# A change to a kernel

A Trainium2 kernel in raw Bass. Each change is traced through the code before it is run; then its result is given, and at the end why.

## The inputs

From the reference program:

~~~python
D_MODEL = 1024
BATCH = 1
SEQ = 1024
DEPTH = 2
DEC_BATCH = 8
DEC_SEQ = 4
PAST_LEN = 2048
PAGE_SIZE = 128
N_MIXERS = 4
GROUP_W = D_MODEL // N_MIXERS
HEAD_DIM = 64
N_HEADS = GROUP_W // HEAD_DIM
CONV_W = 3
DIL_PAIRS = ((128, 1), (512, 4), (2048, 16))
DIL_BLOCK = 128
MAX_WINDOW = 2048
DSA_TOPK = 256
DSA_QBLOCK = 128
IDX_HEADS = 4
IDX_DIM = 32
CHUNK = 128
GMLP_GROUPS = 4
ROPE_THETA = 500000.0
ROPE_FRAC = 4
D_FF = -(-8 * D_MODEL // (3 * 256)) * 256
EPS = 1e-6
SPLIT_SIZES = (GROUP_W,) * 9 + (IDX_HEADS * IDX_DIM, IDX_DIM, IDX_HEADS) + (GROUP_W,) * 2
PROJ_COLS = sum(SPLIT_SIZES)
ATTN_SCALE = HEAD_DIM ** -0.5
kernel_name = "hymba_conv_dilated_dsa_gmlp_step"
_drawn_inputs = setup_inputs
def setup_inputs(seed: int = 0) -> dict:
    key = jax.random.key(seed)
    ks = jax.random.split(key, 24)
    n_pages = PAST_LEN // PAGE_SIZE
    n_pool = (5 * DEC_BATCH * n_pages) // 4
    wb = min(MAX_WINDOW, PAST_LEN)
    def nrm(k, shape, s=1.0):
        return s * jax.random.normal(k, shape, jnp.float32)
    perm = jax.random.permutation(ks[8], n_pool)
    page_table = perm[:DEC_BATCH * n_pages].reshape(DEC_BATCH, n_pages).astype(jnp.int32)
    return {
        "x_prompt": nrm(ks[0], (BATCH, SEQ, D_MODEL)),
        "x_sample": nrm(ks[1], (DEC_BATCH, DEC_SEQ, D_MODEL)),
        "cache_conv_a": nrm(ks[2], (DEPTH, DEC_BATCH, CONV_W - 1, GROUP_W)),
        "cache_k_b": nrm(ks[3], (DEPTH, DEC_BATCH, wb, N_HEADS, HEAD_DIM)),
        "cache_v_b": nrm(ks[4], (DEPTH, DEC_BATCH, wb, N_HEADS, HEAD_DIM)),
        "cache_k_c": nrm(ks[5], (DEPTH, n_pool, PAGE_SIZE, N_HEADS, HEAD_DIM)),
        "cache_v_c": nrm(ks[6], (DEPTH, n_pool, PAGE_SIZE, N_HEADS, HEAD_DIM)),
        "cache_kidx_c": nrm(ks[7], (DEPTH, n_pool, PAGE_SIZE, IDX_DIM)),
        "page_table": page_table,
        "w_in": nrm(ks[9], (DEPTH, D_MODEL, PROJ_COLS), D_MODEL ** -0.5),
        "conv_w_a": nrm(ks[10], (DEPTH, CONV_W, GROUP_W), 0.5),
        "ln_g_d": 1.0 + nrm(ks[11], (DEPTH, GROUP_W), 0.05),
        "ln_b_d": nrm(ks[12], (DEPTH, GROUP_W), 0.02),
        "w_s_d": nrm(ks[13], (DEPTH, GMLP_GROUPS, CHUNK, CHUNK), CHUNK ** -0.5),
        "b_s_d": 1.0 + nrm(ks[14], (DEPTH, GMLP_GROUPS, CHUNK), 0.1),
        "w_o": nrm(ks[15], (DEPTH, D_MODEL, D_MODEL), D_MODEL ** -0.5),
        "w_gate": nrm(ks[16], (DEPTH, D_MODEL, D_FF), D_MODEL ** -0.5),
        "w_up": nrm(ks[17], (DEPTH, D_MODEL, D_FF), D_MODEL ** -0.5),
        "w_down": nrm(ks[18], (DEPTH, D_FF, D_MODEL), D_FF ** -0.5),
        "g_pre_mix": 1.0 + nrm(ks[19], (DEPTH, D_MODEL), 0.05),
        "g_post_mix": 1.0 + nrm(ks[20], (DEPTH, D_MODEL), 0.05),
        "g_pre_ffn": 1.0 + nrm(ks[21], (DEPTH, D_MODEL), 0.05),
        "g_post_ffn": 1.0 + nrm(ks[22], (DEPTH, D_MODEL), 0.05),
    }
def setup_inputs(seed=0):
    import zlib
    import numpy as np
    out = dict(_drawn_inputs(seed))
    spreads = {}
    factors = {'ln_b_d': 2.872}
    for name, (base, spread) in spreads.items():
        noise = np.random.default_rng([zlib.crc32(name.encode()), seed]).standard_normal(out[name].shape)
        drawn = base * np.exp(spread * noise) if base else spread * noise
        out[name] = __import__('jax').numpy.asarray(drawn.astype(out[name].dtype))
    for name, factor in factors.items():
        out[name] = (out[name] * factor).astype(out[name].dtype)
    return out
~~~

## The kernel

This version passes the check below. Parts that the changes do not touch are left out, as marked.

~~~python
from contextlib import ExitStack, contextmanager
import numpy as np
import concourse.bass as bass
from concourse import mybir
ALU = mybir.AluOpType
ACT = mybir.ActivationFunctionType
AX = mybir.AxisListType
F32 = mybir.dt.float32
BF16 = mybir.dt.bfloat16
I32 = mybir.dt.int32
F32R = mybir.dt.float32r
P = 128
D = 1024
DEPTH = 2
SEQ = 1024
# ... lines 16 to 20 left out
GW = 256
# ... lines 22 to 32 left out
KC = D // P
FC = FF // P
NS = DB * DT
TILES = SEQ // P + 1
PT = SEQ // P
T = SEQ + NS
TH = T // 3
NBANK = 8
C_AH, C_AB, C_AC, C_BQ, C_BK, C_BV, C_CQ, C_CK, C_CV = (i * GW for i in range(9))
C_IX = 9 * GW
IXW = IXH * IXD + IXD + IXH
C_DU = C_IX + IXW
C_DV = C_DU + GW
PROJ = C_DV + GW
# ... lines 47 to 50 left out
BLOCKS = [[(C_IX, IXW)], [(C_CV, GW)], [(C_CQ, GW)], [(C_CK, GW)], [(C_DV, GW)], [(C_AH, P), (C_AC, P)], [(C_AH + P, P), (C_AC + P, P)],
          [(C_BQ, GW)], [(C_BK, GW)], [(C_BV, GW)], [(C_AB, GW)], [(C_DU, GW)]]
KIN = PAST // 512 * DB * P
PAGES_AT = 170720
EARLY_END = PAGES_AT + 4 * (KIN + 2 * KC * GW + P + NS + P + NS + 4 * len(SLOTS))
SBUF_END = 229344
def tok(n):
    return P if n < PT else NS
def cols(n):
    return slice(n * P, n * P + tok(n))
# ... lines 61 to 65 left out
def constants():
# ... lines 67 to 88 left out
    out["sum_heads"] = (row[:, None] % NS == r[None, :]).astype(np.float32)
    out["rep_rows"] = (r[:, None] == (hb * DT + ht)[None, :]).astype(np.float32)
    half_head = (row[:, None, None] // 16 % 2 == np.arange(2)[None, :, None]) & (hh[:, None, None] == np.arange(GW)[None, None, :] // HD)
    out["half_head"] = half_head.astype(np.float32).reshape(P, 2 * GW)
# ... lines 93 to 103 left out
    pos[:PT] = np.arange(SEQ).reshape(PT, P)
    pos[PT, :NS] = PAST + t
# ... lines 106 to 117 left out
def program(nc, io):
    nc.disable_value_cache = True
    with ExitStack() as es:
# ... lines 121 to 123 left out
        def sb(name, shape, dt=F32, stack=es):
            return stack.enter_context(nc.sbuf_tensor(name, shape, dt))
# ... lines 126 to 139 left out
        c.sb = sb
        c.ps = es.enter_context(nc.psum_tensor("ps", [P, NBANK, 512], F32))
# ... lines 142 to 151 left out
        c.hT = nc.alloc_sbuf_tensor_at("hT", [P, KC, T], F32, offset=c.act_at)
# ... lines 153 to 171 left out
def load_x(c, st):
    nc, io, ps, xT, hT = c.nc, c.io, c.ps, c.xT, c.hT
# ... lines 174 to 178 left out
    sb = lambda n, shape, dt=F32: c.sb(n, shape, dt, stack=st)
# ... lines 180 to 189 left out
    with nc.Block() as block:
        @block.sync
        def _(sp):
# ... lines 193 to 195 left out
            for n in range(TILES):
                src = io["x_prompt"][0, n * P:n * P + P, :] if n < PT else io["x_sample"].rearrange("b t d -> (b t) d")
# ... lines 198 to 249 left out
        def _(act):
            def keep(*tiles):
                for n in tiles:
                    act.wait_ge(turned, 2 * n + 2)
                    act.activation(xT[:, 4:8, cols(n)], ps[:, (2 * n + 1) % NB_TURN, :].rearrange("p (k t) -> p k t", k=4)[:, :, 0:tok(n)],
                                   ACT.Copy).then_inc(kept_act, 1)
# ... lines 256 to 278 left out
        def _(dve):
            def keep(*tiles):
                for n in tiles:
                    dve.wait_ge(turned, 2 * n + 1)
                    dve.tensor_copy(xT[:, 0:4, cols(n)], ps[:, 2 * n % NB_TURN, :].rearrange("p (k t) -> p k t", k=4)[:, :, 0:tok(n)]).then_inc(kept_dve, 1)
            def first_h(p_):
# ... lines 285 to 289 left out
                for k in range(KC):
                    dve.scalar_tensor_tensor(out=hT[:, k, at(p_)], in0=xT[:, k, at(p_)], scalar=g[:, k:k + 1], in1=r,
# ... lines 292 to 307 left out
def store_y(c, sem, st):
# ... lines 309 to 314 left out
    ps = c.ps
    with nc.Block() as block:
        @block.sync
        def _(sp):
            for n in range(TILES):
# ... lines 320 to 322 left out
                dst = io["y_prompt"][0, n * P:n * P + m, :] if n < PT else io["y_sample"].rearrange("b t d -> (b t) d")
# ... lines 324 to 332 left out
        def _(pe):
            for n in range(TILES):
                m = tok(n)
                for half in range(2):
                    if n >= NY:
                        pe.wait_ge(kept_act if half else kept_dve, n - NY + 1)
                    for q in range(4):
                        k = 4 * half + q
                        ins = pe.transpose(ps[:m, (2 * n + half) % NBANK, q * P:(q + 1) * P], xT[:, k, cols(n)], c.ident[:, :])
                    ins.then_inc(turned, 1)
        @block.scalar
        def _(act):
            for n in range(TILES):
# ... lines 346 to 349 left out
                act.activation(yt[:m, n % NY, 512:1024], ps[:m, (2 * n + 1) % NBANK, :], ACT.Copy).then_inc(kept_act, 1)
# ... lines 351 to 360 left out
def mixer_buffers(c, st):
    def sb(name, shape, dt=F32):
        return c.sb(name, shape, dt, stack=st)
# ... lines 364 to 367 left out
    c.v = {"b": sb("v_b", [P, TILES, GW]), "c": sb("v_c", [P, TILES, GW])}
    c.chunk = {"b": 2, "c": 4}
    c.wi = sb("wi", [P, TILES, IXH])
    c.mask_c = sb("mask_c", [P, P * PT * (PT + 1) // 2], BF16)
    c.mask_s = sb("mask_s", [NS, PAST + NS], BF16)
    c.vn = sb("vn", [P, TILES, GW])
# ... lines 374 to 377 left out
def early_buffers(c, sem):
    at = [PAGES_AT]
    def place(name, shape):
        t = c.nc.alloc_sbuf_tensor_at(name, shape, F32, offset=at[0])
        at[0] += 4 * int(np.prod(shape[1:]))
        return t
    c.ki_in = place("ki_in", [P, PAST // 512, DB, P])
    c.W = place("w_in_slots", [P, 2, KC, GW])
    c.causal, c.new_ok = place("causal", [P, P]), place("new_ok", [NS, NS])
    c.rep_heads, c.sum_heads = place("rep_heads", [NS, P]), place("sum_heads", [P, NS])
    c.bounds = place("count_bounds", [P, 4, len(SLOTS)])
    assert at[0] == EARLY_END
    c.w_in = [sem(f"w_in{i}") for i in range(2)]
    c.ki_sem, c.const_in = [sem(f"ki_in{ch}") for ch in range(PAST // 512)], sem("ix_const_in")
    c.early_sems = [*c.w_in, *c.ki_sem, c.const_in]
    c.wo_raw = c.nc.alloc_sbuf_tensor_at("wo_raw", [P, KC, D], F32, offset=c.m_at + 8 * KC * T + 4 * KC * D)
    c.wo_in = [sem(f"wo_in{k}") for k in range(KC)]
def load_columns(c, sp, g, l):
    w_all, o = c.io["w_in"][l].rearrange("(k p) n -> p k n", p=P), 0
    for a, w in BLOCKS[g]:
        sp.dma_start(c.W[:, g % 2, :, o:o + w], w_all[:, :, a:a + w]).then_inc(c.w_in[g % 2], 16)
        o += w
def load_index_constants(c, sp):
    for dst, name in ((c.causal[:, :], "causal"), (c.rep_heads[:, :], "rep_heads"), (c.sum_heads[:, :], "sum_heads"), (c.new_ok[:, :], "new_ok"),
                      (c.bounds[:, :, :].rearrange("p q r -> p (q r)"), "count_bounds")):
        sp.dma_start(dst, c.io[name]).then_inc(c.const_in, 16)
def load_output_rows(c, sp, k):
    sp.dma_start(c.wo_raw[:, k, :], c.io["w_o"][c.l][k * P:(k + 1) * P, :]).then_inc(c.wo_in[k], 16)
def gather_index_page(c, pool, i, rows):
    page_keys = c.io["cache_kidx_c"].rearrange("l g (j c) d -> (l g j) (c d)", c=4)
    ch, b = i // DB, i % DB
    e = b * (PAST // 512) + ch
    pool.indirect_dma_start(c.ki_in[:, ch, b, :], None, page_keys,
                            bass.IndirectOffsetOnAxis(ap=rows[:, e:e + 1], axis=0)).then_inc(c.ki_sem[ch], 16)
def mask_at(n):
    return slice(P * n * (n + 1) // 2, P * (n + 1) * (n + 2) // 2)
def mix_in(c, st):
    nc, io, ps, hT, l = c.nc, c.io, c.ps, c.hT, c.l
    sb = lambda name, shape, dt=F32: c.sb(name, shape, dt, stack=st)
    s = c.layer_sem
    W = c.W
# ... lines 419 to 424 stand in the diff
    score = {n: sb(f"score_{n}", [P, (n + 1) * P])[:, :] for n in range(TOPK // P, PT)}
    score["s"] = c.acT.rearrange("p k t -> p (k t)")[:NS, 0:NKS]
    junk = {x: c.mask_s[:, :] if x == "s" else c.mask_c[:, mask_at(x)] for x in score}
    causal, rep_heads, sum_heads, new_ok, bounds = c.causal, c.rep_heads, c.sum_heads, c.new_ok, c.bounds
    w_cols = sb("wi_col", [P, 1])
    late_v, late_e = c.vn[:, :, :].rearrange("p n t -> p (n t)"), c.ext_p[:, :, :].rearrange("p k t -> p (k t)")
    relu = late_v[:, 0:2048].rearrange("p (h t) -> p h t", h=IXH)
    ixz = late_v[:, 0:1024].rearrange("p (b t) -> p b t", b=DB)
    ixf, R = late_v[:, 1024:1152], late_v[:, 1152:1664]
    qi4 = late_v[:NS, 1664:2176].rearrange("p (h r d) -> p h r d", h=IXH, r=4)
    qi_tok = late_v[:NS, 2176:2304]
    ki4 = late_e[:, 0:NSTAGE * P].rearrange("p (e r d) -> p e r d", e=NSTAGE, r=4)
    ki_t = late_e[:, 0:1024].rearrange("p (b t) -> p b t", b=DB)
    own = late_e[:, 1024:2048].rearrange("p (b t) -> p b t", b=DB)
    late_k = c.ki_in[:, :, :, :].rearrange("p a b t -> p (a b t)")
    at_k = [0]
    def of_pages(rows, n):
        at_k[0] += n
        return late_k[:rows, at_k[0] - n:at_k[0]]
    equal = of_pages(P, NKS // 2).bitcast(BF16)
    ln_g, ln_b = of_pages(P, GW), of_pages(P, GW)
    cw = of_pages(P, 6).rearrange("p (k i) -> p k i", k=2)
    buf = of_pages(2 * DB, GW)
    NST = 2 + 2 * DB
    state, state_t = of_pages(P, 2 * NST).rearrange("p (k i) -> p k i", k=2), of_pages(NST, GW)
    ws, wT = (of_pages(P, 4 * P).rearrange("p (g t) -> p g t", g=4) for _ in range(2))
    w4 = of_pages(NS, 4 * NS).rearrange("p (g t) -> p g t", g=4)
    b_pair = of_pages(2, 4 * P).rearrange("p (k n t) -> p k n t", k=2, n=2)
    of_half = of_pages(2, P)
    tril, rep_step, own_step = of_pages(P, P), of_pages(DT, NS), of_pages(NS, NS)
    assert at_k[0] <= PAST // 512 * DB * P
    by_dve, by_act = SLOTS[:N_COUNTED], SLOTS[N_COUNTED:]
    ND, NSL = N_COUNTED, len(SLOTS)
    at = {x: slice(j, j + 1) for j, x in enumerate(SLOTS)}
    rows = {x: NS if x == "s" else P for x in SLOTS}
    count, sign, bound, exact = (sb(f"sel_{n}", [P, NSL]) for n in ("count", "sign", "bound", "exact"))
# ... lines 461 to 466 stand in the diff
    staged_out = [s(f"staged_out{i}") for i in range(NSTAGE)]
    v_out = s("v_out")
    mv_set, mv_done, ln_rooted, ln_inv, ln_1, ln_2, ln_done, stats_done = (
        s(f"ln_{n}") for n in ("set", "mv", "rooted", "inv", "1", "2", "done", "stats_done"))
    heads_done, relud, relu_used = s("ix_heads"), s("ix_relu"), s("ix_relu_used")
    names = ("zeroed", "qi4", "ixq_turned", "ixf", "ixz", "w_col", "ki_turned", "ki_copied", "s_heads", "s_relu", "s_sum",
             "s_kept", "step", "cand", "counted", "ended", "unsigned", "sel", "united", "mask")
    q = {n: s(f"ix_{n}") for n in names}
    buf_turned, buf_set, ws_turned, ws_masked, w4_made, w4_masked, gated, gate_kept = (
        s(f"side_{n}") for n in ("buf_turned", "buf_set", "ws_turned", "ws_masked", "w4_made", "w4_masked", "gated", "gate_kept"))
    tap, state_set, state_turned, state_copied, state_out = (s(f"conv_{n}") for n in ("tap", "state_set", "state_turned", "state_copied", "state_out"))
    blocks = BLOCKS
    IX, CV, CQ, CK, DV, A0, A1, BQ, BK, BV, AB, DU = range(len(blocks))
    ROWS = (IX, CV, CQ, CK, DV, BQ, BK, BV)
    loads, at_w = [], [0, 0]
    for g, parts in enumerate(blocks):
        at_w[g % 2] += 16 * len(parts)
        loads.append(at_w[g % 2])
    units = []
    for g in range(len(blocks)):
        units += [(g, n, 0) for n in range(TILES)] if g in ROWS else [(g, e, th) for e in range(2) for th in range(3)]
    NU = len(units)
    first = {g: min(i for i, u in enumerate(units) if u[0] == g) for g in range(len(blocks))}
    block_end = [max(i for i, u in enumerate(units) if u[0] == g) + 1 for g in range(len(blocks))]
    roping = [i for i, (g, n, _) in enumerate(units) if g in (IX, CQ, CK, BQ, BK)]
    rope_at = {i: r for r, i in enumerate(roping)}
    NTP = len(roping)
    TURN_LAG = 4
    chunks = [(n, a, min(512, (n + 1) * P - a)) for n in range(TOPK // P, PT) for a in range(0, (n + 1) * P, 512)]
    HC = PAST // 512
    NCONST, NLATE = 16 * 6, 16 * 12
    CHUNK_AT = TILES
    SAMPLE_AT = CHUNK_AT + len(chunks)
    SPREAD_AT = SAMPLE_AT + 2 * HC + 3
    BITS = 31
    CONST_AT, LN_AT, TAP_AT, GATE_AT = first[A0], first[A0] + 1, first[BQ] + 1, first[BK]
    NGATE = PT // 2 + 1
    jobs = [("step", j) for j in range(BITS)] + [("end", 0)] + [("mask", j) for j in range(len(MASKED))]
    cost = {"step": lambda j: 5400, "end": lambda j: 8000, "mask": lambda j: 1000 + 5.6 * (NKS if MASKED[j] == "s" else (MASKED[j] + 1) * P)}
# ... lines 506 to 512 stand in the diff
    of_dve = [g in (AB, DU) or g in (A0, A1) and n == 1 for g, n, _ in units]
    def wait_freed(eng, i):
        eng.wait_ge(freed_dve if of_dve[i] else freed_act, sum(of_dve[j] == of_dve[i] for j in range(i + 1)))
    def staged(r, e):
        return sum(units[roping[x]][0] in (IX, CK, BK) for x in range(r) if x % NSTAGE == e)
    def kv_rows(name, n):
        if n < PT:
            return io["p_" + name][l][0].rearrange("s h d -> s (h d)")[n * P:(n + 1) * P]
        return io["s_" + name][l].rearrange("b t h d -> (b t) (h d)")
    def kidx_rows(n):
        return io["p_kidx_c"][l][0][n * P:(n + 1) * P] if n < PT else io["s_kidx_c"][l].rearrange("b t d -> (b t) d")
    with nc.Block() as block:
        @block.sync
        def _(sp):
            sp.dma_start(late_e[:, 1024:2048], io["own_col"]).then_inc(in_, 16)
            nv = 0
            for i, (g, n, _) in enumerate(units):
                m = tok(n)
                if g in (CV, BV):
                    wait_freed(sp, i)
                    sp.dma_start(kv_rows("v_c" if g == CV else "v_b", n), c.v["c" if g == CV else "b"][:m, n, :]).then_inc(v_out, 16)
                    nv += 1
                if i in rope_at:
                    r = rope_at[i]
                    sp.wait_ge(roped, r + 1)
                    if g == IX:
                        sp.dma_start(kidx_rows(n), stage[:m, r % NSTAGE, 4 * IXD:5 * IXD]).then_inc(staged_out[r % NSTAGE], 16)
                    elif g in (CK, BK):
                        sp.dma_start(kv_rows("k_c" if g == CK else "k_b", n), stage[:m, r % NSTAGE, :]).then_inc(staged_out[r % NSTAGE], 16)
                if i + 1 == block_end[g] and g + 2 < len(blocks):
                    sp.wait_ge(proj_done, i + 1)
                    load_columns(c, sp, g + 2, l)
                if i == SPREAD_AT:
                    sp.wait_ge(q["ki_turned"], HC)
                    sp.dma_start(ln_g, io["ln_g_d"][l].rearrange("(o n) -> o n", o=1).to_broadcast([P, GW])).then_inc(late_in, 16)
                    sp.dma_start(ln_b, io["ln_b_d"][l].rearrange("(o n) -> o n", o=1).to_broadcast([P, GW])).then_inc(late_in, 16)
                    for k in range(2):
                        sp.dma_start(cw[:, k, :], io["conv_w_a"][l].rearrange("i (k p) -> p k i", p=P)[:, k, :]).then_inc(late_in, 16)
                    sp.dma_start(buf, io["cache_conv_a"][l].rearrange("b i n -> (b i) n")).then_inc(late_in, 16)
                    sp.dma_start(ws, io["w_s_d"][l].rearrange("g t s -> t g s")).then_inc(late_in, 16)
                    for n_ in range(2):
                        sp.dma_start(b_pair[:, :, n_, :], io["b_s_d"][l].rearrange("(k e) t -> e k t", k=2)).then_inc(late_in, 16)
                    sp.dma_start(of_half, io["of_half"]).then_inc(late_in, 16)
                    sp.dma_start(tril, io["tril_t"]).then_inc(late_in, 16)
                    sp.dma_start(rep_step, io["rep_step"]).then_inc(late_in, 16)
                    sp.dma_start(own_step, io["own_step"]).then_inc(late_in, 16)
                if i == first[BV]:
                    sp.wait_ge(ln_done, TILES)
                    sp.dma_start(io["s_v_d"][l].rearrange("b t n -> (b t) n"), c.vn[:NS, PT, :]).then_inc(v_out, 16)
                    nv += 1
                    sp.wait_ge(state_copied, 1)
                    sp.dma_start(io["p_conv_a"][l].rearrange("b i n -> (b i) n"), state_t[0:2, :]).then_inc(state_out, 16)
                    sp.dma_start(io["s_conv_a"][l].rearrange("b i n -> (b i) n"), state_t[2:NST, :]).then_inc(state_out, 16)
            sp.wait_ge(v_out, 16 * nv)
            sp.wait_ge(state_out, 32)
            for ch in range(HC):
                sp.wait_ge(ki_sem[ch], 16 * DB)
            for e in range(NSTAGE):
                sp.wait_ge(staged_out[e], 16 * staged(NTP, e))
        @block.tensor
        def _(pe):
            def project(i):
                g, n, th = units[i]
                if i == 0 or units[i - 1][0] != g:
                    pe.wait_ge(w_in[g % 2], loads[g])
                if before[i] is not None:
# ... lines 579 to 584 stand in the diff
                    for k in range(KC):
                        ins = pe.matmul(ps[:, bank[i], 0:TH], W[:, g % 2, k, n * P:(n + 1) * P], hT[:, k, th * TH:(th + 1) * TH],
                                        start=(k == 0), stop=(k == KC - 1))
                ins.then_inc(proj_done, 1)
            def turn(r):
                g, n, _ = units[roping[r]]
                m = tok(n)
                pe.wait_ge(roped, r + 1)
                if r:
                    pe.wait_ge(tp_freed, r)
                if g == IX:
                    srcs = [stage[:m, r % NSTAGE, 0:P], ki4[:m, r % NSTAGE, :, :].rearrange("p r d -> p (r d)")]
                else:
                    srcs = [stage[:m, r % NSTAGE, e * P:(e + 1) * P] for e in range(2)]
                for e, src in enumerate(srcs):
                    a = e * P
                    ins = pe.transpose(ps[:, 2, a:a + m], src, c.ident[:m, :m])
                ins.then_inc(tp_done, 1)
            def index_heads(k):
                n, a, w = chunks[k]
                pe.wait_ge(tp_freed, n + 1)
                if k:
                    pe.wait_ge(relud, IXH * k)
                for h in range(IXH):
                    ins = pe.matmul(ps[:, 4 + h, 0:w], c.qiT[32 * h:32 * h + 32, cols(n)], c.kiT[32 * h:32 * h + 32, a:a + w], start=True, stop=True)
                ins.then_inc(heads_done, 1)
            def turn_queries():
                pe.wait_ge(q["qi4"], 1)
                for h in range(IXH):
                    ins = pe.transpose(ps[:, 3, h * NS:(h + 1) * NS], qi4[:, h, :, :].rearrange("p r d -> p (r d)"), c.ident[:NS, :NS])
                pe.wait_ge(in_, NCONST)
                pe.matmul(ps[:, 3, P:P + IXH], rep_heads[:, :], c.wi[:NS, PT, :], start=True, stop=True).then_inc(q["ixq_turned"], 1)
            def turn_pages(ch):
                if ch == 0:
                    pe.wait_ge(relud, IXH * len(chunks))
                else:
                    pe.wait_ge(q["s_relu"], ch)
                pe.wait_ge(ki_sem[ch], 16 * DB)
                for b in range(DB):
# ... lines 624 to 626 left out
            def sample_heads(ch):
                pe.wait_ge(q["ki_copied"], ch + 1)
                pe.wait_ge(q["ixz"], 1)
                for b in range(DB):
                    for r in range(4):
                        rr = slice(32 * r, 32 * r + 32)
                        ins = pe.matmul(ps[:, 4 + r, 0:P], ixz[rr, b, :], ki_t[rr, b, :], start=(b == 0), stop=(b == DB - 1), skip_group_check=True)
                ins.then_inc(q["s_heads"], 1)
            def sample_sum(ch):
# ... lines 636 to 639 left out
                pe.matmul(ps[:NS, 3, 0:w], sum_heads[:, :], R[:, 0:w], start=True, stop=True).then_inc(q["s_sum"], 1)
# ... lines 641 to 657 left out
            def gate(x):
# ... lines 659 to 664 left out
                for k in range(2):
                    if tiles[0] < PT:
# ... lines 667 to 670 left out
                    pe.matmul(out, of_half, bias, start=(k == 0), stop=False, skip_group_check=True)
                for j, n in enumerate(tiles):
                    m = tok(n)
                    pe.wait_ge(ln_done, n + 1)
                    for g in range(4):
                        out = ps[64 * (g % 2):64 * (g % 2) + 64, 3, g // 2 * 2 * P + j * P:g // 2 * 2 * P + j * P + m]
                        ins = pe.matmul(out, c.vn[:m, n, g * 64:(g + 1) * 64], wT[:, g, :] if n < PT else w4[:, g, :],
                                        start=False, stop=True, skip_group_check=True)
                ins.then_inc(gated, 1)
            def turn_state():
                pe.wait_ge(w4_masked, 4)
                pe.wait_ge(state_set, 3)
                for k in range(2):
                    ins = pe.transpose(ps[:NST, 3, k * P:(k + 1) * P], state[:, k, :], c.ident[:, :])
                ins.then_inc(state_turned, 1)
            for i in range(NU):
                if i - TURN_LAG in rope_at:
                    turn(rope_at[i - TURN_LAG])
                project(i)
                if CHUNK_AT <= i < SAMPLE_AT:
                    index_heads(i - CHUNK_AT)
                k = i - SAMPLE_AT
                if k == 0:
                    turn_queries()
                if 0 <= k <= 2 * HC and k % 2 == 0:
                    if k < 2 * HC:
                        turn_pages(k // 2)
                    if k:
                        sample_sum(k // 2 - 1)
                if 0 <= k < 2 * HC and k % 2:
                    sample_heads(k // 2)
                if k == 2 * HC + 1:
                    new_heads()
                if k == 2 * HC + 2:
                    sample_sum(HC)
                if 0 <= i - CONST_AT < 3:
                    turn_const(i - CONST_AT)
                if i == TAP_AT + 2:
                    turn_state()
                if 0 <= i - GATE_AT < NGATE:
                    gate(i - GATE_AT)
        @block.scalar
        def _(act):
            def unload(i):
                g, n, th = units[i]
# ... lines 716 to 721 stand in the diff
                        if r >= NSTAGE:
                            act.wait_ge(tp_done, r - NSTAGE + 1)
                            if staged(r, r % NSTAGE):
                                act.wait_ge(staged_out[r % NSTAGE], 16 * staged(r, r % NSTAGE))
                        w = IXW if g == IX else GW
                        dst = stage[:m, r % NSTAGE, 0:w]
                    else:
                        w = GW
                        dst = c.vn[:m, n, :] if g == DV else c.v["c" if g == CV else "b"][:m, n, :]
                    act.activation(dst, src[:, 0:w], ACT.Copy).then_inc(freed_act, 1)
                    return
                a, b = th * TH, (th + 1) * TH
                src = ps[:, bank[i], :]
                k, e = g - A0, min(b, SEQ)
                last = act.activation(c.ext_p[:, k, 2 + a:2 + e], src[:, 0:e - a], ACT.Copy)
                if b > SEQ:
                    last = act.activation(c.ext_s[:, k, :, 2:2 + DT], src[:, SEQ - a:TH].rearrange("p (b t) -> p b t", b=DB), ACT.Copy)
                last.then_inc(freed_act, 1)
            def index_relu(k):
                n, a, w = chunks[k]
                act.wait_ge(heads_done, k + 1)
                for h in range(IXH):
                    if k:
                        act.wait_ge(relu_used, IXH * (k - 1) + h + 1)
                    act.activation(relu[:, h, 0:w], ps[:, 4 + h, 0:w], ACT.Relu).then_inc(relud, 1)
            def copy_pages(ch):
                act.wait_ge(q["ki_turned"], ch + 1)
                if ch:
                    act.wait_ge(q["s_heads"], ch)
                act.activation(ki_t[:, :, :].rearrange("p (r e) t -> p r (e t)", r=4), ps[:, 4:8, 0:2 * P], ACT.Copy).then_inc(q["ki_copied"], 1)
            def count_step(j):
                act.wait_ge(q["cand"], j + 1)
                for x in by_act:
                    act.activation(junk[x], score[x], ACT.Sign, bias=cand[:rows[x], at[x]].bitcast(F32),
                                   accum_out=count[:rows[x], at[x]]).then_inc(q["counted"], 1)
            def unturn(r):
                g, n, _ = units[roping[r]]
                m, x = tok(n), "c" if g in (CQ, CK) else "b"
                act.wait_ge(tp_done, r + 1)
                dst = c.mT[:, c.chunk[x]:c.chunk[x] + 2, cols(n)] if g in (CQ, BQ) else c.kT[x][:, :, cols(n)]
                act.activation(dst, ps[:, 2, 0:2 * P].rearrange("p (q t) -> p q t", q=2)[:, :, 0:m], ACT.Copy).then_inc(tp_freed, 1)
            def keep_gate(x):
                act.wait_ge(gated, x + 1)
                m = 2 * P if 2 * x + 1 < TILES else NS
                act.activation(c.mT[:, 6:8, 2 * x * P:2 * x * P + m], ps[:, 3, :].rearrange("p (k t) -> p k t", k=2)[:, :, 0:m],
                               ACT.Copy).then_inc(gate_kept, 1)
            def background(kind, j):
                if kind == "step":
                    count_step(j)
                elif kind == "end":
                    act.wait_ge(q["ended"], 1)
                    for x in MASKED:
                        act.activation(score[x], score[x], ACT.Copy, scale=sign[:rows[x], at[x]]).then_inc(q["unsigned"], 1)
                elif j:
                    make_mask(j - 1)
            def make_mask(j):
                x = MASKED[j]
                act.wait_ge(q["united"], j + 1)
                if x == "s":
                    act.activation(junk[x][:, 0:PAST].rearrange("p (h t n) -> p h t n", h=HC, t=4),
                                   score[x][:, 0:PAST].rearrange("p (h n t) -> p h t n", h=HC, t=4), ACT.Copy, bias=NEG, scale=-NEG)
                    act.activation(junk[x][:, PAST:], score[x][:, PAST:], ACT.Copy, bias=NEG, scale=-NEG).then_inc(q["mask"], 1)
                    return
                act.activation(junk[x], score[x], ACT.Copy, bias=NEG, scale=-NEG).then_inc(q["mask"], 1)
            done = 0
            for i in range(NU):
                if i - TURN_LAG in rope_at and units[i - TURN_LAG][0] != IX:
                    unturn(rope_at[i - TURN_LAG])
# ... lines 790 to 831 left out
        def _(dve):
# ... lines 833 to 838 left out
            def rotate(i):
                g, n, _ = units[i]
                r = rope_at[i]
                m, e = tok(n), rope_at[i] % NSTAGE
# ... lines 843 to 857 left out
                if g == IX:
# ... lines 859 to 863 left out
                    if n == PT:
# ... lines 865 to 867 left out
            def unload(r):
                g, n, _ = units[roping[r]]
                m = tok(n)
                dve.wait_ge(tp_done, r + 1)
                dve.tensor_copy(c.qiT[:, cols(n)], ps[:, 2, 0:m])
                dve.tensor_copy(c.kiT[:, cols(n)], ps[:, 2, P:P + m]).then_inc(tp_freed, 1)
# ... lines 874 to 1011 left out
            def keep_state():
                dve.wait_ge(state_turned, 1)
                dve.tensor_copy(state_t, ps[:NST, 3, 0:GW]).then_inc(state_copied, 1)
            def multiply(i):
                g, e, th = units[i]
                a, b = th * TH, (th + 1) * TH
                dve.wait_ge(proj_done, i + 1)
                if g in (AB, DU):
# ... lines 1020 to 1022 left out
                    dve.tensor_tensor(x, x, ps[:, bank[i], 0:TH], ALU.mult).then_inc(freed_dve, 1)
# ... lines 1024 to 1026 left out
                last = dve.tensor_tensor(c.ext_p[:, k, 2 + a:2 + e], c.ext_p[:, k, 2 + a:2 + e], ps[:, bank[i], 0:e - a], ALU.mult)
                if b > SEQ:
                    last = dve.tensor_tensor(c.ext_s[:, k, :, 2:2 + DT], c.ext_s[:, k, :, 2:2 + DT],
                                             ps[:, bank[i], SEQ - a:TH].rearrange("p (b t) -> p b t", b=DB), ALU.mult)
# ... lines 1031 to 1040 left out
            dve.wait_ge(in_, NCONST)
# ... lines 1042 to 1048 left out
            for i in range(NU):
                g, n, th = units[i]
                if i - TURN_LAG in rope_at and units[i - TURN_LAG][0] == IX:
                    unload(rope_at[i - TURN_LAG])
                if i in rope_at:
# ... lines 1054 to 1093 left out
def attend(c, st):
    nc, io, ps, l = c.nc, c.io, c.ps, c.l
    sb = lambda name, shape, dt=F32: c.sb(name, shape, dt, stack=st)
    s = c.layer_sem
    flat, used = c.hT[:, :, :].rearrange("p k t -> p (k t)"), [0]
# ... lines 1099 to 1107 left out
    half_head, row_tok = sb("half_head", [P, 2, GW]), sb("row_tok", [P, NS])
    own_half = sb("own_half", [P, 2, GW])
    bias_b = sb("bias_b", [P, SEQ])
    S = sb("scores", [P, 2, 2, SEQ])
    PTs = sb("probs_t", [P, 2, PT, P])
# ... lines 1113 to 1117 left out
    jobs = [(x, n, p) for x in order for n in reversed(range(PT)) for p in range(2)]
# ... lines 1119 to 1123 left out
    O_BANK, K_BANK, S_BANK = 4, 5, 7
# ... lines 1125 to 1153 left out
        _, x, ci, a, nt, b = items[i]
# ... lines 1155 to 1160 left out
    def wait_loaded(eng, i):
        before = [j for j in range(i % NSLOT, i + 1, NSLOT)]
        if items[i][1] == "c":
            eng.wait_ge(by_pool[i % NSLOT], 16 * sum(items[j][1] == "c" for j in before))
        else:
            eng.wait_ge(by_sp[i % NSLOT], 16 * sum(len(loads_of(j)) for j in before if items[j][1] == "b"))
# ... lines 1167 to 1181 left out
    NPC = sum(g[0] == "c" for g in pgroups)
# ... lines 1183 to 1207 left out
    for _, todo in waiting:
# ... lines 1209 to 1229 left out
    for j in range(J + 2):
# ... lines 1231 to 1240 left out
        if 1 <= j <= J:
            mine = batches_of[j - 1]
            for e in range(0, len(mine), 2):
                step("turn", *mine[e:e + 2], cost=0.11 * sum(batches[b][3] for b in mine[e:e + 2]))
# ... lines 1245 to 1247 left out
    with nc.Block() as block:
# ... lines 1249 to 1263 left out
        def _(pool):
# ... lines 1265 to 1271 left out
            for i in range(NSLOT):
                pool.wait_ge(by_pool[i], 16 * sum(items[j][1] == "c" for j in range(i, 2 * NK, NSLOT)))
# ... lines 1274 to 1276 left out
        def _(pe):
            def score(i):
# ... lines 1279 to 1282 left out
                for hh in range(2):
                    r = slice(64 * hh, 64 * hh + 64)
                    ins = pe.matmul(ps[:, hh, 0:w], c.mT[r, c.chunk[x] + p, cols(n)], c.kT[x][r, p, a:a + w], start=True, stop=True)
# ... lines 1286 to 1294 left out
            def values(j):
# ... lines 1296 to 1299 left out
                for t in range(n + 1):
                    for hh in range(2):
                        h = 2 * p + hh
                        pe.matmul(ps[64 * hh:64 * hh + 64, O_BANK, 0:P], c.v[x][:, t, h * HD:(h + 1) * HD], PTs[:, hh, t, :],
                                  start=(t == 0), stop=(t == n), skip_group_check=True)
# ... lines 1305 to 1319 left out
            def quad(Q, hf):
# ... lines 1321 to 1324 left out
                if u == 0 and hf == 0:
                    pe.wait_ge(q["qz"], 2 * order.index(x) + 2)
# ... lines 1327 to 1329 left out
                for hp in range(2):
                    for j in range(QB):
                        ins = pe.matmul(ps[32 * j:32 * j + 32, S_BANK, 2 * P * hf:2 * P * hf + w], qz[x][:, hp, b0 + j, :], kt[:, hf, j, hp, 0:w],
                                        start=(u == 0 and hf == 0 and hp == 0), stop=(x == "b" and u == 1 and hp == 1), skip_group_check=True)
                if u and hf and x == "c":
                    pe.wait_ge(q["rep_16"], 1)
                    pe.matmul(ps[:, S_BANK, 0:nt * P], rep_rows_16[:, :], c.mask_s[:, a * P:(a + nt) * P], start=False, stop=True,
                              skip_group_check=True).then_inc(q["qk"], 1)
# ... lines 1338 to 1346 left out
            def turn_probs(g):
                x, a, nt = pgroups[g]
                pe.wait_ge(q["exp"], order.index(x) + 1)
# ... lines 1350 to 1355 left out
                bank = K_BANK + g % 2
                if nt == 0:
                    ins = pe.transpose(ps[:NS, bank, 0:P], SS[x][:, a * P:a * P + NS], c.ident[:, :])
                for t in range(nt):
                    ins = pe.transpose(ps[:, bank, t * P:(t + 1) * P], SS[x][:, (a + t) * P:(a + t + 1) * P], c.ident[:, :])
# ... lines 1361 to 1364 left out
            def value_group(g):
                x, ci, a, nt, b0 = kitems[QB * g]
                u = b0 // QB
                if g in (0, NQ_C):
# ... lines 1369 to 1373 left out
                    for h in range(2):
                        pe.matmul(ps[:, S_BANK, h * GW:(h + 1) * GW], PSs[x][:NS, tiles[x], :], c.v[x][:NS, PT, :],
                                  start=(h == 0), stop=False, skip_group_check=True)
                for j in range(QB):
                    wait_loaded(pe, NK + QB * g + j)
                for t in range(nt):
                    for j in range(QB):
                        src = slots[(NK + QB * g + j) % NSLOT].rearrange("p (t n) -> p t n", t=4)
                        ins = pe.matmul(ps[32 * j:32 * j + 32, S_BANK, u * GW:(u + 1) * GW], PSs[x][:, a + t, 32 * j:32 * j + 32],
                                        src[:, t, :], start=False, stop=(ci == len(chunks[x]) - 1 and t == nt - 1), skip_group_check=True)
                ins.then_inc(q["pv"], 1)
            def gather(x):
                xi = order.index(x)
# ... lines 1387 to 1426 left out
        def _(act):
# ... lines 1428 to 1435 left out
            def unload(b):
# ... lines 1437 to 1440 left out
                act.activation(PTs[:, hh, a:a + nb, :].rearrange("p b t -> p (b t)"), ps[:, 2 + b % 2, 0:nb * P], ACT.Copy).then_inc(unloaded, 1)
            def copy_keys(i, hf):
# ... lines 1443 to 1446 left out
                act.activation(dst, src, ACT.Copy).then_inc(q["copied_act"], 1)
            def soft(x):
                act.wait_ge(q["max"], order.index(x) + 1)
                act.activation(SS[x], SS[x], ACT.Exp, bias=smx[x][:, 0:1], accum_out=ssm[x][:, 0:1]).then_inc(q["exp"], 1)
            def copy_probs(g):
# ... lines 1452 to 1457 left out
                act.activation(dst, src, ACT.Copy).then_inc(q["p_act"], 1)
            def keep_inverse(j):
# ... lines 1460 to 1462 left out
                act.activation(inv_cols[:, j % 2, :], ps[:, O_BANK, P:2 * P], ACT.Copy).then_inc(inv_kept, 1)
# ... lines 1464 to 1478 left out
        def _(dve):
# ... lines 1480 to 1504 left out
            def out(j):
                x, n, p = jobs[j]
                dve.wait_ge(inv_kept, j + 1)
                dve.tensor_tensor(c.mT[:, c.chunk[x] + p, cols(n)], ps[:, O_BANK, 0:P], inv_cols[:, j % 2, :], ALU.mult).then_inc(out_done, 1)
# ... lines 1509 to 1523 left out
            def soft(x):
                xi, N = order.index(x), tiles[x] * P
# ... lines 1526 to 1542 left out
            def own_rows(x):
                xi = order.index(x)
# ... lines 1545 to 1550 left out
                for h in range(2):
                    dve.scalar_tensor_tensor(out=own_half[:, h, :], in0=ps[:, S_BANK, h * GW:(h + 1) * GW], scalar=srs[x][:, 0:1],
                                             in1=half_head[:, h, :], op0=ALU.mult, op1=ALU.mult).then_inc(q["owned"], 1)
            def copy_out(x):
                xi = order.index(x)
# ... lines 1556 to 1558 left out
            def place_queries(x):
                xi = order.index(x)
# ... lines 1561 to 1573 left out
                for u in range(2):
                    part = slice(16 * u, 16 * u + 16)
                    dve.tensor_copy(qz[x][:, :, QB * u:QB * u + QB, part],
                                    qf[x][:, :, :].rearrange("p a (j r) -> p a j r", j=QB)[:, :, :, part]).then_inc(q["qz"], 1)
# ... lines 1578 to 1601 left out
            for i in range(NSLOT):
                dve.wait_ge(by_pool[i], 16 * sum(items[j][1] == "c" for j in range(i, 2 * NK, NSLOT)))
# ... lines 1604 to 1611 left out
def channel(c, st):
    nc, io, ps, l, xT, mT, hT = c.nc, c.io, c.ps, c.l, c.xT, c.mT, c.hT
# ... lines 1614 to 1616 left out
    bank = lambda b: ps[:, b, 0:TH]
# ... lines 1618 to 1647 left out
    blocks = []
    for p_, fs in enumerate(parts):
        for i, f in enumerate(fs):
            blocks += [("gate", p_, i, wg[:, :, f * P:(f + 1) * P]), ("up", p_, i, wu[:, :, f * P:(f + 1) * P])]
        if p_ + 1 < len(parts):
            blocks += [("down", p_, d, wd[:, fs[0]:fs[-1] + 1, d * P:(d + 1) * P]) for d in range(KC)]
    NB = len(blocks)
    last = parts[-1]
    NL = len(last)
    sources = [b[3] for b in blocks] + [wd[:, f, :].rearrange("p (d n) -> p d n", d=KC) for f in last]
    slot = lambda j: j % 3 if j < NB + 3 else j - NB
    loads_before = lambda j: sum(slot(x) == slot(j) for x in range(j))
# ... lines 1660 to 1662 left out
    kind = lambda n: blocks[seq[n][0]][0]
    nth = [sum(kind(x) == kind(n) for x in range(n + 1)) for n in range(len(seq))]
    chunk = lambda p_, i: parts[p_][i]
    down_end = [max(j for j in range(NB) if blocks[j][:2] == ("down", p_)) for p_ in range(len(parts) - 1)]
# ... lines 1667 to 1679 left out
    with nc.Block() as block:
        @block.sync
        def _(sp):
# ... lines 1683 to 1705 left out
            for th in range(3):
                sp.dma_start(third(hT, th), third(xpark, th)).then_inc(x1_in[th], 16)
# ... lines 1708 to 1718 left out
        def _(pe):
            def terms(b, hi, lo, x_hi, x_lo, first, end):
                for i, (w, x) in enumerate(((hi, x_hi), (hi, x_lo), (lo, x_hi))):
                    ins = pe.matmul(bank(b), w, x, start=first and i == 0, stop=end and i == 2)
                return ins
            def add_up(rows, b, sem):
                pe.matmul(bank(b), c.ones[:, :], rows, start=True, stop=True).then_inc(sem, 1)
# ... lines 1726 to 1757 left out
            for n, (j, th) in enumerate(seq):
                what, p_, i, _ = blocks[j]
# ... lines 1760 to 1789 left out
            def take_y(d):
# ... lines 1791 to 1793 left out
                pe.matmul(bank(6), c.ones[:, :], sq2[:, d % 2, :] if d else acc2[:, :], start=d == 0, stop=d == KC - 1).then_inc(d_taken, 1)
            def take_x(th, *ks):
                for k in ks:
# ... lines 1797 to 1800 left out
                    ins = pe.matmul(bank(7), c.ones[:, :], hT[:, k, of(th)], start=k == 0, stop=k == KC - 1)
# ... lines 1802 to 1847 left out
        def _(act):
            def split_m(th, k):
                act.activation(act_hi[:, k, of(th)], mT[:, k, of(th)], ACT.Copy).then_inc(m_hi, 1)
            def keep(th, d):
# ... lines 1852 to 1856 left out
                act.activation(sq[:, d % 2, :] if d else acc[:, :], bank(d), ACT.Square).then_inc(m_sq, 1)
# ... lines 1858 to 1861 left out
                act.activation(y(th, d), bank(d), ACT.Copy).then_inc(y_kept, 1)
            def root(r):
# ... lines 1864 to 1866 left out
                act.activation(rstd[:, :], bank(7), ACT.Sqrt, bias=c.eps[:, 0:1], scale=1.0 / D).then_inc(m_root, 1)
# ... lines 1868 to 1871 left out
            def split_h(th, *ks):
                for k in ks:
                    act.wait_ge(h_raw, KC * th + k + 1)
                    act.activation(act_hi[:, k, of(th)], y(th, k), ACT.Copy).then_inc(h_hi, 1)
            def split_w(j):
                K = sources[j].shape[1]
                act.wait_ge(w_in[slot(j)], 16 * (loads_before(j) + 1))
                act.activation(w_hi[slot(j)][:, 0:K, :], w_raw[slot(j)][:, 0:K, :], ACT.Copy).then_inc(w_hi_done, 1)
            for k in range(KC):
                act.wait_ge(wo_in[k], 16)
                act.activation(wo_hi[:, k, :], wo_raw[:, k, :], ACT.Copy).then_inc(wo_hi_done, 1)
# ... lines 1883 to 1924 left out
            for n, (j, th) in enumerate(seq):
# ... lines 1926 to 1929 left out
                if kind(n) == "gate":
                    f = chunk(*blocks[j][1:3])
# ... lines 1932 to 1936 left out
                    act.activation(sg[:, f % 2, of(th)], bank(n % 8), ACT.Silu).then_inc(sg_done, 1)
# ... lines 1938 to 1950 left out
            def root_y(th):
# ... lines 1952 to 1955 left out
                act.activation(rstd1[:, :], bank(6), ACT.Sqrt, bias=c.eps[:, 0:1], scale=1.0 / D).then_inc(d_root, 1)
            def root_x(th):
# ... lines 1958 to 1960 left out
                act.activation(rstd2[:, :], bank(7), ACT.Sqrt, bias=c.eps[:, 0:1], scale=1.0 / D).then_inc(x2_root, 1)
            def square_x2(th, *ks):
                for k in ks:
                    act.wait_ge(x2_done, KC * th + k + 1)
                    act.activation(hT[:, k, of(th)], xT[:, k, of(th)], ACT.Square).then_inc(x2_sq, 1)
# ... lines 1966 to 2050 left out
        def _(dve):
# ... lines 2052 to 2079 left out
            for n, (j, th) in enumerate(seq):
                what, p_, i, _ = blocks[j]
# ... lines 2082 to 2084 left out
                if what == "up":
# ... lines 2086 to 2089 left out
                    dve.tensor_tensor(raw, bank(n % 8), sg[:, chunk(p_, i) % 2, of(th)], ALU.mult).then_inc(mul, 1)
# ... lines 2091 to 2095 left out
                elif p_ == 0:
                    if i == 0 and th == 0:
                        dve.wait_ge(parked, 48)
                    dve.tensor_copy(xT[:, i, of(th)], bank(n % 8)).then_inc(dn, 1)
                else:
                    dve.tensor_tensor(xT[:, i, of(th)], bank(n % 8), xT[:, i, of(th)], ALU.add).then_inc(dn, 1)
            def finish(th, *ds):
                for d in ds:
                    dve.wait_ge(d_mm, KC * th + d + 1)
                    dve.tensor_tensor(xT[:, d, of(th)], bank(down_bank(th, d)), xT[:, d, of(th)], ALU.add).then_inc(y_done, 1)
# ... lines 2106 to 2114 left out
            def new_x(th, *ks):
                for k in ks:
# ... lines 2117 to 2119 left out
                    dve.tensor_tensor(xT[:, k, of(th)], xT[:, k, of(th)], hT[:, k, of(th)], ALU.add).then_inc(x2_done, 1)
            def next_h(th, *ks):
                for k in ks:
                    dve.scalar_tensor_tensor(out=hT[:, k, of(th)], in0=xT[:, k, of(th)], scalar=gains[:, 3, k:k + 1], in1=rstd2[:, :],
# ... lines 2124 to 2157 left out
_OUTS = [("y_prompt", (1, SEQ, D)), ("y_sample", (DB, DT, D)), ("p_conv_a", (DEPTH, 1, 2, GW)),
         ("p_k_b", (DEPTH, 1, SEQ, NH, HD)), ("p_v_b", (DEPTH, 1, SEQ, NH, HD)),
         ("p_k_c", (DEPTH, 1, SEQ, NH, HD)), ("p_v_c", (DEPTH, 1, SEQ, NH, HD)), ("p_kidx_c", (DEPTH, 1, SEQ, IXD)),
         ("s_conv_a", (DEPTH, DB, 2, GW)), ("s_k_b", (DEPTH, DB, DT, NH, HD)), ("s_v_b", (DEPTH, DB, DT, NH, HD)),
         ("s_k_c", (DEPTH, DB, DT, NH, HD)), ("s_v_c", (DEPTH, DB, DT, NH, HD)), ("s_kidx_c", (DEPTH, DB, DT, IXD)),
         ("s_v_d", (DEPTH, DB, DT, GW))]
def build(nc, shapes):
    io = {n: nc.dram_tensor(f"in_{n}", sh, dt, kind="ExternalInput").ap() for n, (sh, dt) in shapes.items()}
    for n, sh in _OUTS:
        io[n] = nc.dram_tensor(f"out_{n}", sh, F32, kind="ExternalOutput").ap()
# ... lines 2168 to 2177 left out
~~~

## The check

Each version is built for the chip and then run in the instruction-level simulator with its race detector on. The run must end, and the outputs must be finite and agree with the reference within bounds. A version can fail by a data race, a semaphore race, a deadlock, NaN or inf, wrong values, a read of memory that it has not written, or a refusal by the build. The simulator fills memory that was never written with NaN and refuses most reads of bytes that still belong to an earlier tile.

## Change 1, to the kernel above

~~~diff
--- before.py
+++ after.py
@@ -419,6 +419,7 @@
     c.phase_sems.extend(c.early_sems)
     NSTAGE = 4
     stage = sb("stage", [P, NSTAGE, GW])
+    part = sb("sample_part", [P, GW])
     r1, r2 = sb("rope_1", [P, 5, HD // 4]), sb("rope_2", [P, 5, HD // 4])
     st6, mv, ln_r = sb("ln_stats", [P, TILES, 6]), sb("ln_mv", [P, TILES, 2]), sb("ln_r", [P, TILES])
     NKS = PAST + NS
@@ -461,6 +462,7 @@
     prefix, cand, ok, low, high, flip = (sb(f"sel_{n}", [P, NSL], I32) for n in ("prefix", "cand", "ok", "low", "high", "flip"))
     rank_max = sb("rank_max", [P, NSL])
     w_in, ki_sem, in_, late_in = c.w_in, c.ki_sem, c.const_in, s("late_in")
+    part_kept = s("part_kept")
     proj_done, freed_act, freed_dve = s("proj_done"), s("proj_freed_act"), s("proj_freed_dve")
     rope_1, rope_2, roped = s("rope_1"), s("rope_2"), s("roped")
     tp_done, tp_freed = s("tp_done"), s("tp_freed")
@@ -506,7 +508,7 @@
     ends = [sum(cost[kind](j) for kind, j in jobs[:x + 1]) for x in range(len(jobs))]
     due, done_by = 0, {}
     for i in range(SPREAD_AT, NU):
-        due += (3500 - (900 if i in rope_at else 0)) if units[i][0] in ROWS else 4300
+        due += ((3500 if units[i][1] < PT else 1500) - (900 if i in rope_at else 0)) if units[i][0] in ROWS else 4300
         done_by[i] = sum(e <= due for e in ends)
     bank = [i % 2 if i < SPREAD_AT else (0, 1, 4, 5, 6, 7)[(i - SPREAD_AT) % 6] for i in range(NU)]
     before = [max((j for j in range(i) if bank[j] == bank[i]), default=None) for i in range(NU)]
@@ -579,6 +581,15 @@
                     wait_freed(pe, before[i])
                 if g in ROWS:
                     m, w = tok(n), sum(x for _, x in blocks[g])
+                    if n == 0:
+                        for k in range(KC):
+                            pe.matmul(ps[k % 4 * NS:k % 4 * NS + NS, bank[i], GW:GW + w], hT[:, k, cols(PT)], W[:, g % 2, k, 0:w],
+                                            start=(k < 4), stop=(k >= 4), skip_group_check=True)
+                    if n == PT:
+                        pe.wait_ge(in_, NCONST)
+                        pe.wait_ge(part_kept, ROWS.index(g) + 1)
+                        pe.matmul(ps[:m, bank[i], 0:w], sum_heads[:, :], part[:, 0:w], start=True, stop=True).then_inc(proj_done, 1)
+                        return
                     for k in range(KC):
                         ins = pe.matmul(ps[:m, bank[i], 0:w], hT[:, k, cols(n)], W[:, g % 2, k, 0:w], start=(k == 0), stop=(k == KC - 1))
                 else:
@@ -716,6 +727,9 @@
                 act.wait_ge(proj_done, i + 1)
                 if g in ROWS:
                     m = tok(n)
+                    if n == 0:
+                        w = sum(x for _, x in blocks[g])
+                        act.activation(part[:, 0:w], ps[:, bank[i], GW:GW + w], ACT.Copy).then_inc(part_kept, 1)
                     src = ps[:m, bank[i], :]
                     if i in rope_at:
                         r = rope_at[i]
~~~

### Trace

1. The hunks in order:
   - A new SBUF tile `part`, [P, 256] F32, which is 1024 bytes per partition.
   - A new semaphore `part_kept`.
   - The `due` increment for row units with `n == PT` falls from 3500 to 1500.
   - PE `project`: at `n == 0`, eight matmuls write columns GW:GW+w of `bank[i]`, on four groups of 32 partitions. At `n == PT`, one matmul of `sum_heads` by `part` replaces eight.
   - ACT `unload`: at `n == 0`, a copy of columns GW:GW+w into `part`, with `part_kept` +1.

2. Space. The early area holds KIN = 4·8·128 = 4096 floats, 4096 for W, 320 for four constants and 4·7 = 28 bounds, taking SLOTS to be the seven keys of `score`. That is 8540 floats or 34160 bytes, so EARLY_END = 170720 + 34160 = 204880. SBUF_END − EARLY_END = 24464.
   The `sb` tiles of `mix_in`, each rounded up to 32 bytes, are: stage 4096, ropes 640, LN 224+96+64, scores 512·(3+…+8) = 16896, `w_cols` 32, and eleven selection tiles 352. The total is 22400, or 23424 with `part`. If the stack of this phase lies between those two ends, 1040 bytes remain. The lines that set the stack's base are left out, so nothing shown makes the tile too large.

3. Unit numbering. Row groups have 9 units and the others 6: IX 0–8, CV 9–17, CQ 18–26, CK 27–35, DV 36–44, A0 45–50, A1 51–56, BQ 57–65, BK 66–74, BV 75–83, AB 84–89, DU 90–95. There are 1+1+2+2+2+2 = 10 chunks, so SAMPLE_AT = 19 and SPREAD_AT = 19+8+3 = 30. Units with n = 0 are 0, 9, 18, 27, 36, 57, 66, 75, in banks 0, 1, 0, 1, 0, 5, 0, 5.

4. Are the new matmuls legal? The stationary operand is `hT[:, k, cols(PT)]`, 128 by 32. The moving operand is `W[:, g % 2, k, 0:w]`, 128 by 256 (164 for IX). The output starts at partitions 0, 32, 64 or 96 and ends at column 512 at most, inside one bank. The output start is a column tile position that the tensor engine accepts. Closed.

5. Do the written-bits come out right? k = 0..3 use `start=(k < 4)`, each on its own quadrant. The Trainium skill's PSUM page says that a first matmul clears bits over bank × written quadrants, so k = 1 does not clear quadrant 0. k = 4..7 return to quadrants 0..3 with the bits set and add. Quadrant j ends with the terms k = j and k = j+4.
   The ordinary group then starts at k == 0 over all partitions and clears the whole bank's bits. Does that damage the partial sums? Only bits are cleared, data stays, and no later matmul of that unit writes columns 256 and up. Both subgroups are finished before this start. Closed.

6. Is the bank free for the wider write? `wait_freed(pe, before[i])` stands in front of the new block. The A groups used columns up to 352 of these banks, and they are freed by unit, whole. For unit 57 in bank 5, the previous unit is 51, with its freed count. Unit 36 waits for 30. Unit 9 waits for 7. The weight wait `pe.wait_ge(w_in[g % 2], loads[g])` also precedes, since n = 0 is the first unit of its group. `hT` is read without a wait, and `cols(PT)` was read in this block before. The A units read it too, as part of the last third. The new read at unit 0 is earlier than the old one at unit 8, but load_x's own `with nc.Block()` encloses the writes of `hT` for the first layer. The lines that hand over at the second layer are left out, and no read of `hT` printed here has a semaphore per token tile.

7. ACT side. `act.wait_ge(proj_done, i + 1)` precedes the copy. PE matmuls complete in program order (the Trainium skill, tensor engine page), so the increment of the last matmul covers the eight partial ones. The copy reads 128 partitions × w columns, all written. `freed_act` is still raised once per unit, by the later activation. ScalarE's queue is strict FIFO, and the printed A path likewise raises `freed_act` only on its second activation, `last`. PE therefore re-enters the bank after both reads.

8. `part` has one buffer. Write after read: the copy at unit 9 waits for `proj_done >= 10`, while unit 8's matmul that reads `part` raises it to 9 and completes earlier. The last pair is the same: write at 75 waits for 76, while the read at 74 raises it to 75. Read after write: PE waits for `part_kept >= ROWS.index(g) + 1`. ROWS lists groups in ascending order, so IX needs 1, DV 5, BQ 6 and BV 8. ACT increments once per row group, eight times. None of the row groups is in `of_dve`, so all go through ACT's unload. Closed.

9. Can PE at n = PT wait for ever? It waits for an ACT copy eight units back. Unit 8 already needs unit 6 freed by ACT. After the spread the distance is 6: unit 65 needs 59 freed, which is after the copy at 57. Unit 35 is in bank (5)%6 → 7, possibly with no earlier unit, and needs the copy at 27. The ACT work printed for iteration 27 (unturn of unit 23, pages, relu) depends on PE work issued before project(35). The new copy also stands before the stage waits. No cycle appears.
   `pe.wait_ge(in_, NCONST)` needs 96: five constant loads plus `own_col`, the first DMA of the sync queue. It is the full sum, so partial completions cannot meet it.

10. Value. `sum_heads[row, r]` is 1 where row % 32 == r, so the product adds partitions r, r+32, r+64 and r+96 of `part`, hence all eight k terms for token r. K = 128, M = 32, N = w; everything is F32. `sum_heads` lies outside `late_k`, which reuses only `ki_in`, so it stays intact to unit 83. The output rows :32 and columns 0:w are what ACT reads. `proj_done` +1 is on that matmul before `return`, keeping one increment per unit. The reordering of an fp32 sum changes only the last bits; a near tie in the selection could turn, but that is small.

11. The schedule. Jobs never reached by `done_by` would be lost unless a left-out tail catches them, so are they all reached? Costs: 31·5400 = 167400, end 8000. With MASKED as all seven score keys, masks cost 7000 + 5.6·(4224 + 2080) = 42302.4. The total is 217702.4.
    The new `due`: CK 5·2600 + 600 = 13600; DV 28000 + 1500 = 29500; A0 and A1 51600; BQ and BK 2·(20800 + 600) = 42800; BV 29500; AB and DU 51600. The sum is 218600. The last end is below it by 898, so `done_by[95]` covers every job. A smaller MASKED only widens the gap. `done_by` is one table computed once; the loops that consume it are left out.

12. Names. `part` inside `mix_in` has no other printed assignment; the `part = slice(...)` belongs to `attend`. `w` in ACT's unload is set again before its next use. Output shift: `load_columns` for g + 2 still waits for the block's last `proj_done`, which comes after every read of W.

13. Weighing. The riskiest new access is ACT's rewrite of the single `part`, closed by `act.wait_ge(proj_done, i + 1)` and PE order. Next is the partial-sum bit handling, closed by quadrant-wise clearing. The tightest number is the job budget, 898 above the need, then the SBUF margin with an unseen base. No fault was found, and the forecast is a pass.

Verdict before the run: it passes the check (chance of passing: 89 in 100).

### Result

The version passed the check. It also gave the right result on a Trainium2 chip.

## Why change 1 passed

A near version failed with a data race:

~~~text
PsumBankConflict: PSUM bank conflict (core 0): Activation READ(ps) and the earlier PE WRITE(ps) both use PSUM bank 0, partitions 0-31, and nothing orders them: the earlier instruction is PE instruction #113 and engine Activation is only synchronized with PE instructions through #105.
Prior Instruction I-1079 :  PE Matmult out=[dt.float32@ps_set:[[4096, 128], [1, 164]]] in=[dt.float32@w_in_slots_51_set+1792:[[4096, 128], [1, 164]], dt.float32@hT_49_set+7392:[[8448, 128], [1, 128]]] start_tensor_calc=False stop_tensor_calc=True tile_size=(128, 128) tile_position=(0, 0)  update:S[proj_done]++1
[cut]
~~~

From that version to this one:

~~~diff
--- before.py
+++ after.py
@@ -463,5 +463,5 @@
     rank_max = sb("rank_max", [P, NSL])
     w_in, ki_sem, in_, late_in = c.w_in, c.ki_sem, c.const_in, s("late_in")
-    part_done, part_kept = s("part_done"), s("part_kept")
+    part_kept = s("part_kept")
     proj_done, freed_act, freed_dve = s("proj_done"), s("proj_freed_act"), s("proj_freed_dve")
     rope_1, rope_2, roped = s("rope_1"), s("rope_2"), s("roped")
@@ -584,7 +584,6 @@
                     if n == 0:
                         for k in range(KC):
-                            ins = pe.matmul(ps[k % 4 * NS:k % 4 * NS + NS, bank[i], GW:GW + w], hT[:, k, cols(PT)], W[:, g % 2, k, 0:w],
+                            pe.matmul(ps[k % 4 * NS:k % 4 * NS + NS, bank[i], GW:GW + w], hT[:, k, cols(PT)], W[:, g % 2, k, 0:w],
                                             start=(k < 4), stop=(k >= 4), skip_group_check=True)
-                        ins.then_inc(part_done, 1)
                     if n == PT:
                         pe.wait_ge(in_, NCONST)
@@ -726,11 +725,10 @@
             def unload(i):
                 g, n, th = units[i]
-                if g in ROWS and n == 0:
-                    act.wait_ge(part_done, ROWS.index(g) + 1)
-                    w = sum(x for _, x in blocks[g])
-                    act.activation(part[:, 0:w], ps[:, bank[i], GW:GW + w], ACT.Copy).then_inc(part_kept, 1)
                 act.wait_ge(proj_done, i + 1)
                 if g in ROWS:
                     m = tok(n)
+                    if n == 0:
+                        w = sum(x for _, x in blocks[g])
+                        act.activation(part[:, 0:w], ps[:, bank[i], GW:GW + w], ACT.Copy).then_inc(part_kept, 1)
                     src = ps[:m, bank[i], :]
                     if i in rope_at:
~~~

The easiest place to break was ACT's copy of the partial sums. They sit in columns `GW:GW + w` of `bank[i]`. After writing them, PE writes the ordinary group of the same unit into columns `0:w` of that bank, on all four quadrants.

The Trainium skill's PSUM page gives the deciding rule: TensorE and ScalarE may not be in one bank × quadrant at once, and disjoint columns do not help. Data being complete is therefore not enough; the bank must be quiet.

`act.wait_ge(proj_done, i + 1)` now stands before the copy, and `proj_done` rises only on the unit's last matmul. The reverse side is held by the bank's `wait_freed`, since `freed_act` rises on the later activation.

The near version waited on `part_done`, raised by the last of the eight partial matmuls. Its message shows the gap. PE #113 writes `ps` `[1, 164]` in bank 0 with `hT` at +7392 = 7·1056 and `S[proj_done]++1`, the k = 7 matmul of unit 0. Activation was synchronized only through #105, eight matmuls earlier, which is likely the one that raised `part_done`.

The single `part` is safe too: the copy at unit 9 needs `proj_done` 10, while the matmul reading `part` at unit 8 raises it to 9.

The trace in hindsight. The forecast was right. Step 7 decided it with the right wait, but used it only to show that the partial matmuls are complete. It did not name ACT reading while PE writes the ordinary group, and step 13 ranked the rewrite of `part` as riskiest.

Step 7 is false in "raises `freed_act` only on its second activation": with TH = 352, a second activation exists only where `b > SEQ`, at th = 2.

Step 9 is false in "the ACT work printed for iteration 27 (unturn of unit 23, pages, relu)": only the unturn call is printed; the rest of that loop is left out.

The other counts hold: 23424 bytes, SPREAD_AT 30, 218600 against 217702.4. The pass settles step 2's unseen stack base, the second-layer handover and the job tail for this build.

To carry over. When ScalarE reads a side result from a PSUM bank that TensorE goes on writing, check that its wait covers the last matmul into that bank and quadrant before TensorE waits for the read, not only the matmul that produced the columns read.
